# Two-by-two block product with seven multiplications for the first query/key slab and the first value slab, with the attention start-up reordered around it

A Trainium2 kernel in Tile, reviewed for correctness before it was run.

## The reference

~~~python
import math
import jax, jax.numpy as jnp
from jax import lax
import numpy as np
D_MODEL = 1024
BATCH = 1
SEQ = 512
DEPTH = 2
N_MIXERS = 2
N_CONV = (DEPTH + 1) // 2
N_ATTN = DEPTH // 2
CONV_WIDTH = 31
N_HEADS = 8
HEAD_DIM = D_MODEL // (2 * N_HEADS)
V_DIM = 2 * HEAD_DIM
Q_BLOCK = 128
NUM_BUCKETS = 32
MAX_EXACT = NUM_BUCKETS // 2
MAX_DISTANCE = 128
D_FF = int(math.ceil(8 * D_MODEL / 3 / 256) * 256)
PLE_DIM = 256
EPS = 1e-6
kernel_name = "hybrid_conformer_diffattn_trunk"
def rms_norm(x, g):
    xf = x.astype(jnp.float32)
    y = xf * lax.rsqrt(jnp.mean(xf * xf, axis=-1, keepdims=True) + EPS)
    return (y * g.astype(jnp.float32)).astype(x.dtype)
def layer_norm(x, g, b):
    xf = x.astype(jnp.float32)
    mu = jnp.mean(xf, axis=-1, keepdims=True)
    xc = xf - mu
    var = jnp.mean(xc * xc, axis=-1, keepdims=True)
    y = xc * lax.rsqrt(var + EPS) * g.astype(jnp.float32) + b.astype(jnp.float32)
    return y.astype(x.dtype)
def conformer_conv(x, w_pw1, b_pw1, dw_w, dw_b, ln_g, ln_b, w_pw2, b_pw2):
    a = x @ w_pw1 + b_pw1
    u = a[..., :D_MODEL] * jax.nn.sigmoid(a[..., D_MODEL:])
    u = lax.conv_general_dilated(
        u, dw_w[:, None, :].astype(u.dtype), window_strides=(1,),
        padding=[(CONV_WIDTH - 1, 0)],
        dimension_numbers=("NWC", "WIO", "NWC"),
        feature_group_count=D_MODEL) + dw_b
    u = jax.nn.silu(layer_norm(u, ln_g, ln_b))
    return u @ w_pw2 + b_pw2
def t5_bucket(dist):
    n = jnp.maximum(dist, 0)
    is_small = n < MAX_EXACT
    nf = jnp.maximum(n, 1).astype(jnp.float32)
    large = MAX_EXACT + (jnp.log(nf / MAX_EXACT) / math.log(MAX_DISTANCE / MAX_EXACT)
                         * (NUM_BUCKETS - MAX_EXACT)).astype(jnp.int32)
    large = jnp.minimum(large, NUM_BUCKETS - 1)
    return jnp.where(is_small, n, large)
def diff_attention(x, w_qkv, q_g, k_g, lq1, lk1, lq2, lk2, sub_g, w_o, rel_bias, lambda_init):
    B, S, _ = x.shape
    qkv = x @ w_qkv
    q, k, v = jnp.split(qkv, 3, axis=-1)
    q = rms_norm(q.reshape(B, S, N_HEADS, 2, HEAD_DIM), q_g) * (HEAD_DIM ** -0.5)
    k = rms_norm(k.reshape(B, S, N_HEADS, 2, HEAD_DIM), k_g)
    v = v.reshape(B, S, N_HEADS, V_DIM)
    q = jnp.transpose(q, (0, 2, 3, 1, 4))
    k = jnp.transpose(k, (0, 2, 3, 1, 4))
    v = jnp.transpose(v, (0, 2, 1, 3))
    lam = (jnp.exp(jnp.sum(lq1.astype(jnp.float32) * lk1.astype(jnp.float32)))
           - jnp.exp(jnp.sum(lq2.astype(jnp.float32) * lk2.astype(jnp.float32)))
           + lambda_init)
    n_blk = S // Q_BLOCK
    qb = jnp.moveaxis(q.reshape(B, N_HEADS, 2, n_blk, Q_BLOCK, HEAD_DIM), 3, 0)
    k_pos = jnp.arange(S, dtype=jnp.int32)
    def block(args):
        q_blk, bi = args
        q_pos = bi * Q_BLOCK + jnp.arange(Q_BLOCK, dtype=jnp.int32)
        dist = q_pos[:, None] - k_pos[None, :]
        bias = jnp.transpose(rel_bias[t5_bucket(dist)], (2, 0, 1)).astype(jnp.float32)
        logits = jnp.einsum('bhcqd,bhckd->bhcqk', q_blk, k).astype(jnp.float32)
        logits = logits + bias[None, :, None]
        logits = jnp.where(dist >= 0, logits, -jnp.inf)
        probs = jax.nn.softmax(logits, axis=-1)
        w = probs[:, :, 0] - lam * probs[:, :, 1]
        return jnp.einsum('bhqk,bhkd->bhqd', w.astype(v.dtype), v)
    outs = lax.map(block, (qb, jnp.arange(n_blk, dtype=jnp.int32)))
    o = jnp.transpose(outs, (1, 0, 3, 2, 4)).reshape(B, S, N_HEADS, V_DIM)
    o = rms_norm(o, sub_g) * (1.0 - lambda_init)
    return o.reshape(B, S, N_HEADS * V_DIM) @ w_o
def swiglu(x, w_gate, w_up, w_down):
    return (jax.nn.silu(x @ w_gate) * (x @ w_up)) @ w_down
def setup_inputs(seed: int = 0) -> dict:
    key = jax.random.key(seed)
    ks = iter(jax.random.split(key, 64))
    f32 = jnp.float32
    def nrm(shape, scale):
        return jax.random.normal(next(ks), shape, f32) * scale
    def gain(shape):
        return 1.0 + nrm(shape, 0.05)
    D = D_MODEL
    return {
        "x": nrm((BATCH, SEQ, D), 1.0),
        "p": nrm((DEPTH, BATCH, SEQ, PLE_DIM), 1.0),
        "conv_norm_g": gain((N_CONV, D)),
        "conv_w_pw1": nrm((N_CONV, D, 2 * D), D ** -0.5),
        "conv_b_pw1": nrm((N_CONV, 2 * D), 0.02),
        "conv_dw_w": nrm((N_CONV, CONV_WIDTH, D), CONV_WIDTH ** -0.5),
        "conv_dw_b": nrm((N_CONV, D), 0.02),
        "conv_ln_g": gain((N_CONV, D)),
        "conv_ln_b": nrm((N_CONV, D), 0.02),
        "conv_w_pw2": nrm((N_CONV, D, D), D ** -0.5),
        "conv_b_pw2": nrm((N_CONV, D), 0.02),
        "attn_norm_g": gain((N_ATTN, D)),
        "attn_w_qkv": nrm((N_ATTN, D, 3 * D), D ** -0.5),
        "attn_q_norm_g": gain((N_ATTN, HEAD_DIM)),
        "attn_k_norm_g": gain((N_ATTN, HEAD_DIM)),
        "attn_lambda_q1": nrm((N_ATTN, HEAD_DIM), 0.1),
        "attn_lambda_k1": nrm((N_ATTN, HEAD_DIM), 0.1),
        "attn_lambda_q2": nrm((N_ATTN, HEAD_DIM), 0.1),
        "attn_lambda_k2": nrm((N_ATTN, HEAD_DIM), 0.1),
        "attn_sub_norm_g": gain((N_ATTN, V_DIM)),
        "attn_w_o": nrm((N_ATTN, D, D), D ** -0.5),
        "rel_bias": nrm((NUM_BUCKETS, N_HEADS), 0.5),
        "ffn_norm_g": gain((DEPTH, D)),
        "ffn_w_gate": nrm((DEPTH, D, D_FF), D ** -0.5),
        "ffn_w_up": nrm((DEPTH, D, D_FF), D ** -0.5),
        "ffn_w_down": nrm((DEPTH, D_FF, D), D_FF ** -0.5),
        "ple_norm_g": gain((DEPTH, D)),
        "ple_w_gate": nrm((DEPTH, D, D), D ** -0.5),
        "ple_w_proj": nrm((DEPTH, PLE_DIM, D), PLE_DIM ** -0.5),
    }
def reference(x, p, conv_norm_g, conv_w_pw1, conv_b_pw1, conv_dw_w, conv_dw_b, conv_ln_g,
              conv_ln_b, conv_w_pw2, conv_b_pw2, attn_norm_g, attn_w_qkv, attn_q_norm_g,
              attn_k_norm_g, attn_lambda_q1, attn_lambda_k1, attn_lambda_q2, attn_lambda_k2,
              attn_sub_norm_g, attn_w_o, rel_bias, ffn_norm_g, ffn_w_gate, ffn_w_up, ffn_w_down,
              ple_norm_g, ple_w_gate, ple_w_proj):
    h = x
    for i in range(DEPTH):
        j = i // N_MIXERS
        if i % N_MIXERS == 0:
            u = rms_norm(h, conv_norm_g[j])
            h = h + conformer_conv(u, conv_w_pw1[j], conv_b_pw1[j], conv_dw_w[j], conv_dw_b[j],
                                   conv_ln_g[j], conv_ln_b[j], conv_w_pw2[j], conv_b_pw2[j])
        else:
            lambda_init = 0.8 - 0.6 * math.exp(-0.3 * i)
            u = rms_norm(h, attn_norm_g[j])
            h = h + diff_attention(u, attn_w_qkv[j], attn_q_norm_g[j], attn_k_norm_g[j],
                                   attn_lambda_q1[j], attn_lambda_k1[j], attn_lambda_q2[j],
                                   attn_lambda_k2[j], attn_sub_norm_g[j], attn_w_o[j],
                                   rel_bias, lambda_init)
        u = rms_norm(h, ffn_norm_g[i])
        h = h + swiglu(u, ffn_w_gate[i], ffn_w_up[i], ffn_w_down[i])
        gate = jax.nn.sigmoid(rms_norm(h, ple_norm_g[i]) @ ple_w_gate[i])
        h = h + gate * (p[i] @ ple_w_proj[i])
    return h
_drawn_inputs = setup_inputs
def setup_inputs(seed=0):
    import zlib
    import numpy as np
    out = dict(_drawn_inputs(seed))
    spreads = {}
    factors = {'conv_b_pw1': 3.077,
     'conv_ln_b': 3.371,
     'attn_q_norm_g': 3.123,
     'attn_k_norm_g': 3.233,
     'attn_lambda_k1': 2.939,
     'attn_lambda_k2': 4.573,
     'attn_sub_norm_g': 2.749,
     'ple_norm_g': 5.69}
    for name, (base, spread) in spreads.items():
        noise = np.random.default_rng([zlib.crc32(name.encode()), seed]).standard_normal(out[name].shape)
        drawn = base * np.exp(spread * noise) if base else spread * noise
        out[name] = __import__('jax').numpy.asarray(drawn.astype(out[name].dtype))
    for name, factor in factors.items():
        out[name] = (out[name] * factor).astype(out[name].dtype)
    return out
~~~

## The kernel before

This version passed the check below.

Parts that the change does not touch are left out, as marked.

~~~python
import math
from functools import partial
from contextlib import ExitStack, nullcontext
import numpy as np
import concourse.bass as bass
import concourse.tile as tile
from concourse import mybir
from concourse._compat import with_exitstack
from concourse.masks import make_identity
F32 = mybir.dt.float32
F32R = mybir.dt.float32r
AF = mybir.ActivationFunctionType
ALU = mybir.AluOpType
AX = mybir.AxisListType
PSUM = bass.MemoryType.PSUM
DRAM = bass.MemoryType.DRAM
P = 128
S = 512
D = 1024
NC = D // P
NH = 8
DH = 64
KW = 31
DFF = 2816
FC = DFF // P
PARTS = [(0, 6), (6, 8), (14, 8)]
EPS = 1e-6
LAMBDA_INIT = 0.8 - 0.6 * math.exp(-0.3 * 1)
NEG = -1.0e30
RW = 640
VEC = {}
_at = 0
for _n, _c in (
    ("conv_g", 8), ("b_pw1", 16), ("dw_b", 8), ("ln_g", 8), ("ln_b", 8), ("b_pw2", 8),
    ("attn_g", 8), ("ffn_g0", 8), ("ffn_g1", 8), ("ple_g0", 8), ("ple_g1", 8),
    ("sub_g", 1), ("q_g", 1), ("k_g", 1),
):
    VEC[_n] = (_at, _c)
    _at += _c
NV = _at
SHIFT = 1
WARM = 9
ALONE = (7,)
CUTS = 2
LO_ON_POOL = (2, 4, 6)
PE_TAPS = (0, 0, 0, 0, 0, 0, 0, 4)
POOL_TAPS = (10, 0, 11, 0, 11, 0, 0, 7)
PHASED = (1, 3, 5, 6)
BETWEEN = ((), (0,), (), (1, 2), (), (3, 4), (), (5,))
BEHIND = ((), (), (), (), (), (), (), (6,))
NPH = 4
FG = P // NPH
LAGS = (KW + NPH - 2) // NPH + 1
LEAD = LAGS - 1
TAPS = []
for _c in range(NC):
    if _c in PHASED:
        TAPS += [(_c, g, m) for g in range(NPH) for m in (0, 4)] + [(_c, None, LAGS - 1)]
    else:
        TAPS += [(_c, j) for j in range(0, PE_TAPS[_c], 4)]
KDUP = "G"
HALVES = slice(0, DH), slice(DH, P)
LT = 2
LA = 4
PACK = True
OPS_AT = (1, 2, 4, 5)
HOOKS = {5: (None,), 6: (1, 3), 7: (0, 2, 4, 5)}
HT = S // 2
PACE1 = ("","s","ss","","","","","","","S","S","Ss","","Sss","sSss","sss","s")
GLO = 1
QKV = (("q", 0, (0, 0, 0, 0)), ("v", 0, (1, 1, 1, 2)), ("q", 1, (1, 1, 1, 2)), ("q", 2, (1, 1, 2, 1)), ("v", 1, (1, 1, 2, 2)), ("q", 3, (1, 1, 1, 1)))
PROJ1 = 16 + 2 + 8 + 2 * FC + 3 * NC + 8 + 4 * len(QKV)
@with_exitstack
def trunk(ctx, tc, xT, xtok, pT, wts, diag, dww, vec, rel, onehot, lamv, out):
    nc = tc.nc
    V, A, G, T = nc.vector, nc.scalar, nc.gpsimd, nc.tensor
    pool = ctx.enter_context(tc.tile_pool(name="sb", bufs=1))
    psum = ctx.enter_context(tc.tile_pool(name="ps", bufs=1, space=PSUM))
    dram = ctx.enter_context(tc.tile_pool(name="dr", bufs=1, space=DRAM))
    uid = [0]
    def sb(shape, tag, bufs, dt=F32):
        uid[0] += 1
        return pool.tile(shape, dt, tag=tag, name=f"{tag}_{uid[0]}", bufs=bufs)
    def ps(tag, bufs, shape=(P, S)):
        uid[0] += 1
        return psum.tile(list(shape), F32, tag=tag, name=f"{tag}_{uid[0]}", bufs=bufs)
    mm = lambda: ps("mm", 4)
    sc = lambda: ps("sc", 2)
    tp = lambda: ps("tp", 2)
    wk = lambda dt=F32, shape=(P, S): sb(list(shape), "wk", 4, dt)
    big = lambda dt=F32, shape=(P, S): sb(list(shape), "big", 5, dt)
    f = lambda ap: ap.bitcast(F32)
    vt = sb([P, 480], "vec", 1)[:, :NV]
    nc.scalar.dma_start(vt, vec)
    def col(name, i=0):
        a, _ = VEC[name]
        return vt[:, a + i : a + i + 1]
    ident = sb([P, P], "ident", 1)
    make_identity(nc, ident)
    ones_r = sb([P, P], "ones", 1, F32R)
    ones = f(ones_r)
    powers = sb([P, 2 * P], "mhalf", 1)
    mhalf, meps = powers[:, :8], powers[:, 8:16]
    V.memset(mhalf, -0.5)
    V.memset(meps, DH * EPS)
    t = wk()[:, 0:P]
    h = [sb([P, S], f"h{c}", 1) for c in range(NC)]
    V.memset(t, 1.0)
    V.tensor_copy(ones_r, t)
    t = tp()
    for k in range(WARM):
        T.matmul(t[:, 0:P], ident, ones, start=True, stop=True)
    wnext = [0]
    loaded = [None]
    def weight(n=1024, pieces=1, between=(), eng=V, after=(None, None), home=None, parts=None, bufs=1):
        i = wnext[0]
        wnext[0] += 1
        raw = sb([P, 1024], *(home or ("wraw", 2)))
        hi = sb([P, 1024], *((parts[0], bufs) if parts else ("whi", 4)), F32R)
        lo = sb([P, 1024], *((parts[1], bufs) if parts else ("wlo", 4)), F32R)
        for k in range(pieces):
            cut = slice(k * n // pieces, (k + 1) * n // pieces)
            loaded[0] = nc.sync.dma_start(raw[:, cut], wts[i, :, cut])
            if k < len(between):
                between[k]()
            with tc.issue_after(after[1].ins) if after[1] else nullcontext():
                A.copy(hi[:, cut], raw[:, cut])
            with tc.issue_after(after[0].ins) if after[0] else nullcontext():
                eng.tensor_tensor(lo[:, cut], raw[:, cut], f(hi[:, cut]), ALU.subtract)
        return hi, lo
    def mm3(acc, a, b, first, last, **kw):
        (ah, al), (bh, bl) = a, b
        T.matmul(acc, al, bh, start=first, stop=False, **kw)
        T.matmul(acc, ah, bh, start=False, stop=False, **kw)
        return T.matmul(acc, ah, bl, start=False, stop=last, **kw)
    def weight_in_h(i, c):
        raw = sb([P, 1024], "wraw", 2)
        nc.sync.dma_start(raw, wts[i])
        parts = [], []
        for k in range(2):
            cut = slice(k * S, (k + 1) * S)
            hi, lo = (sb([P, S], f"h{c + 2 * j + k}", 1, F32R) for j in range(2))
            A.copy(hi, raw[:, cut])
            V.tensor_tensor(lo, raw[:, cut], f(hi), ALU.subtract)
            parts[0].append(hi)
            parts[1].append(lo)
        return parts
    def wpart(w, k):
        return tuple(
            t[k // 4][:, (k % 4) * P : (k % 4 + 1) * P] if isinstance(t, list) else t[:, k * P : (k + 1) * P] for t in w
        )
    def both(t):
        return t[:, 0], t[:, 1]
    def row_sums(t):
        s = sb([P, P // 2], "r8", 2)[:, :4]
        V.tensor_reduce(out=s, in_=t.rearrange("p (b k) -> p b k", b=4), op=ALU.add, axis=AX.X)
        return s
    def split_scaled(src, scale, hi, lo):
        A.activation(hi, src, AF.Copy, scale=scale)
        V.scalar_tensor_tensor(lo, src, scale, f(hi), ALU.mult, ALU.subtract)
    class Norm:
        def __init__(self, g, acc_engine=None):
# ... lines 163 to 165 left out
        def split(self, c, home=None):
            hi, lo = home or both(sb([P, 2, S], f"A{c}", 1, F32R))
            split_scaled(h[c], col(self.g, c), hi, lo)
            self.u.append((hi, lo))
        def chunk(self, c):
            self.split(c)
            if c == 0:
                self.acc = sb([P, S], "acc", 1)
                A.activation(self.acc, h[c], AF.Square)
            else:
                sq = wk()
                self.square = A.activation(sq, h[c], AF.Square)
                self.last = self.eng.tensor_tensor(self.acc, self.acc, sq, ALU.add)
        def factors_of(self, sums):
            self.dg = diagonal(rsqrt_cols(sums, 4, 1.0 / D))
        def columns(self):
            t = tp()
            for b in range(4):
                cut = slice(b * P, (b + 1) * P)
                T.transpose(t[:, cut], self.acc[:, cut], ident)
            return rsqrt_cols(row_sums(t), 4, 1.0 / D)
        def diagonal(self):
            r = self.columns()
            rh = sb([P, P // 2], "r8", 2, F32R)[:, :4]
            rl = sb([P, P // 2], "v8", 2)[:, :4]
            V.tensor_copy(rh, r)
            V.tensor_tensor(rl, r, f(rh), ALU.subtract)
            self.dg = diagonal(f(rh), F32R), diagonal(rl, F32R)
        def rows(self):
            r = sb([P, S], "rb", 1)
            self.spread = spread(self.dg)
            last_rows[0] = A.copy(r, self.spread)
            return r
        def scale_again(self):
            u, late = [], []
            with tc.manual_schedule(engines={V.engine, A.engine}):
                for c in range(NC):
                    t = wk()
                    V.scalar_tensor_tensor(t, h[c], col(self.g, c), self.spread, ALU.mult, ALU.mult)
                    if late:
                        V.tensor_tensor(*late.pop(), ALU.subtract)
                    hi, lo = both(sb([P, 2, S], f"A{c}", 1, F32R))
                    self.last_hi = A.copy(hi, t)
                    if c in LO_ON_POOL:
                        self.pool_lo = G.tensor_tensor(lo, t, f(hi), ALU.subtract)
                    else:
                        late.append((lo, t, f(hi)))
# ... lines 213 to 216 left out
    last_pow = [None]
    def rsqrt_cols(src, n, inv):
        v = sb([P, P // 2], "v8", 2)[:, :8]
        last_v[0] = V.tensor_scalar(v[:, :n], src, inv, EPS, ALU.mult, ALU.add)
# ... lines 221 to 254 left out
    def load(c):
        nc.sync.dma_start(h[c], xT[c])
    def fetch(i, cut, eng=nc.sync):
        return eng.dma_start(raws[i][:, cut], wts[i, :, cut])
    fetch(1, pieces[0], nc.scalar)
# ... lines 260 to 291 left out
    with tc.manual_schedule(engines={V.engine, A.engine}):
# ... lines 293 to 310 left out
        norm.factors_of(sums_x)
    def pfeatures(layer, parts):
        for k, (hi, lo) in enumerate(parts):
            raw = sb([P, 1024], "wraw", 2)[:, :S]
# ... lines 315 to 319 left out
    last_product = [None]
    def project(ph, m, w, o, step=lambda: None, gate=nullcontext):
        acc = mm()
        for k in range(2):
# ... lines 324 to 330 left out
    PAD = KW - 1
# ... lines 332 to 362 left out
    def phased_in(c, src):
        d = dram.tile([P, S], F32, tag=f"pi{c}", name=f"pi{c}")
# ... lines 365 to 409 left out
    def phased_out(c):
        o = big()
        A.copy(o, accs[c])
        d = dram.tile([P, S], F32, tag=f"po{c}", name=f"po{c}")
# ... lines 414 to 613 left out
    sums["mean"] = tp()
    def turned_blocks(t, src):
        for b in range(4):
            cut = slice(b * P, (b + 1) * P)
# ... lines 618 to 652 left out
    z = []
    def rest(c):
        return V.tensor_tensor(z[c][1], y[c], f(z[c][0]), ALU.subtract)
    with tc.manual_schedule(engines={V.engine, A.engine}):
# ... lines 657 to 677 left out
        for c in range(3, NC + 1):
# ... lines 679 to 686 left out
            if c == 3:
                third = lo, hi
    def linear(n_in, src, consume, group0=1, before=None, after=None, split={}, home=None, given={}, at={}):
        m = 0
        while m < NC:
# ... lines 692 to 728 left out
    class Operands:
        def __init__(self, norm, spare):
# ... lines 731 to 736 left out
            self.at = {n: [None] * 4 for n in ("B11", "B21", "B22", "T1", "T2", "T3", "T4")}
        def chunk(self, k, rb):
            ub = sb([P, 2, S], "B6", 1)
            u1, u2 = both(ub)
# ... lines 741 to 762 left out
    class Unit:
        def __init__(self, n, first, raws):
            self.n, self.first = n, first
            self.raws = raws
# ... lines 767 to 769 left out
        def load(self):
# ... lines 771 to 776 left out
            self.s3 = sb([P, 2, S], f"A{6 + self.n % 2}", 1)[:, 0]
        def two(self, src, a, b):
            hi, lo = sb([P, 2, S], "whi", 4, F32R), sb([P, 2, S], "wlo", 4, F32R)
            A.copy(hi, src)
            V.tensor_tensor(lo, src, f(hi), ALU.subtract)
            for j, n in enumerate((a, b)):
                self.w[n] = hi[:, j], lo[:, j]
        def prep(self, step):
            (r0, r1), s, s3 = self.raw, self.sums, self.s3
            if step == 0:
# ... lines 787 to 807 left out
            else:
                self.two(r1, "S4", "A22")
        def product(self, acc, w, b, first):
            for k in range(4):
                cut = slice(k * P, (k + 1) * P)
# ... lines 813 to 848 left out
    class Up(Unit):
        def start(self):
            self.out = wk(), wk()
            self.done = [0, 0]
        def ready(self, j, k):
            o, g = self.out[j], self.gate.out[j]
            cut = slice(k * HT, (k + 1) * HT)
            if j == 1:
                V.tensor_tensor(o[:, cut], self.a[:, :HT] if k == 0 else o[:, cut], g[:, cut], ALU.mult)
            self.done[j] += 1
            if self.done[j] < 2:
# ... lines 860 to 862 left out
            hid = both(sb([P, 2, S], f"B{self.at + j}", 1, F32R))
            A.copy(hid[0], o)
            V.tensor_tensor(hid[1], o, f(hid[0]), ALU.subtract)
            self.hid[self.at + j] = hid
    def ffn(norm, after, spare):
        rb = None
        ops = Operands(norm, spare)
        def units(n, hid):
            us = []
            for i in range(0, n, 2):
                g, u = Gate(2 * (i // 2), i == 0, "A"), Up(2 * (i // 2) + 1, False, "wraw")
                g.hid = hid
                u.gate, u.at, u.hid = g, i, hid
# ... lines 876 to 879 left out
        def run(us):
            for n, x in enumerate(us):
                last = us[n - 1] if n else None
                nxt = us[n + 1] if n + 1 < len(us) else None
                x.start()
                if nxt:
# ... lines 886 to 890 left out
                if nxt:
                    nxt.prep(1)
                if last:
                    last.p(4)
                x.p(6)
                if nxt:
                    nxt.prep(2)
                if last:
                    last.p(3)
                x.p(5)
                if nxt:
# ... lines 902 to 908 left out
        us = None
        for at, (f0, n) in enumerate(PARTS):
            if us:
                run(us)
# ... lines 913 to 915 left out
            for i in range(0 if us else n):
                wg, wu = weight(), weight()
                pg, pu = mm(), mm()
                for k in range(NC):
                    mm3(pg, wpart(wg, k), norm.u[k], k == 0, k == NC - 1)
                if rb is None:
                    norm.diagonal()
                for k in range(NC):
                    mm3(pu, wpart(wu, k), norm.u[k], k == 0, k == NC - 1)
                if rb is None:
                    rb = norm.rows()
                tg, tu = big(), big()
                V.tensor_tensor(tg, pg, rb, ALU.mult)
                A.activation(tg, tg, AF.Silu)
                V.tensor_tensor(tu, pu, rb, ALU.mult)
                V.tensor_tensor(tu, tu, tg, ALU.mult)
                hl = sb([P, 2, S], f"B{i}", 1, F32R)
                A.copy(hl[:, 0], tu)
                V.tensor_tensor(hl[:, 1], tu, f(hl[:, 0]), ALU.subtract)
                hid.append((hl[:, 0], hl[:, 1]))
                if i in OPS_AT:
                    ops.chunk(OPS_AT.index(i), rb)
            def add(m, acc):
                V.tensor_tensor(h[m], acc, h[m], ALU.add)
                if at == len(PARTS) - 1:
                    after.chunk(m)
            hooks = {}
            if at < len(PARTS) - 1:
                n2 = PARTS[at + 1][1]
                now = wnext[0]
                wnext[0] += NC
                us = units(n2, [None] * n2)
                end = wnext[0]
                wnext[0] = now
                x = us[0]
                for m, steps in HOOKS.items():
                    hooks[m] = partial(lambda steps: [x.load() if k is None else x.prep(k) for k in steps], steps)
            linear(n, hid, add, 2, at=hooks)
            if hooks:
                wnext[0] = end
    def ple(norm, pp, after, last_cuts=1):
        def sums(m, cuts=1):
            w = weight()
            for i in range(cuts):
                cut = slice(i * S // cuts, (i + 1) * S // cuts)
                acc = mm()[:, cut]
                for k in range(NC):
                    mm3(acc, wpart(w, k), tuple(t[:, cut] for t in norm.u[k]), k == 0, k == NC - 1)
                yield m, acc, cut
        def gate(m, acc, cut):
            t = big()[:, cut]
            V.tensor_tensor(t, acc, rb[:, cut], ALU.mult)
            A.activation(t, t, AF.Sigmoid)
            V.tensor_tensor(t, t, pp[m][:, cut], ALU.mult)
            V.tensor_tensor(h[m][:, cut], h[m][:, cut], t, ALU.add)
            after(m, cut)
        first = list(sums(0))
        norm.diagonal()
        second = list(sums(1))
        rb = norm.rows()
        for part in first + second:
            gate(*part)
        for m in range(2, NC):
            for part in sums(m, last_cuts if m == NC - 1 else 1):
                gate(*part)
    def spare0():
        pairs = {1: ("C5", 2), 2: ("C5", 2), 3: ("C4", 2)}
        def uppers(k):
            if k == 0:
                return sb([P, S], "wth", 2, F32R), sb([P, S], "wtl", 2, F32R)
            return both(sb([P, 2, S], *pairs[k], F32R))
        return tops(lambda k: f"C{k}"), uppers, lowers
    n2 = Norm("ple_g0")
    ffn(norm, n2, spare0)
    norm = Norm("attn_g")
    ple(n2, pp, lambda m, cut: norm.chunk(m))
    rl = sb([33, NH], "big", 5)
    V.memset(rl, 1.0)
    oh = sb([33, RW], "C0", 2)
    with tc.issue_after(n2.square.ins):
        nc.scalar.dma_start(rl[0:32, :], rel)
        nc.scalar.dma_start(oh, onehot)
    brow = sb([NH, RW], "C1", 2)
    for k in range(2):
        t = tp()
        T.matmul(t[0:NH, 0 : RW // 2], rl, oh[:, k * (RW // 2) : (k + 1) * (RW // 2)], start=True, stop=True)
        V.tensor_copy(brow[:, k * (RW // 2) : (k + 1) * (RW // 2)], t[0:NH, 0 : RW // 2])
    scr = dram.tile([NH, RW], F32, tag="scr", name="scr")
    nc.scalar.dma_start(scr, brow)
    def bias(hd):
        b = sb([P, S], "bias", 2)
        nc.scalar.dma_start(b, bass.AP(scr.tensor, scr.offset + hd * RW, [[1, P], [1, S]]))
        return b
    lv = wk(F32, (P, 4, DH))
    nc.scalar.dma_start(lv, bass.AP(lamv.tensor, lamv.offset, [[0, P], [DH, 4], [1, DH]]))
    V.tensor_tensor(lv[:, 0:2], lv[:, 0:2], lv[:, 2:4], ALU.mult)
    lam = powers[:, 16:24]
    V.tensor_reduce(out=lam[:, 0:2], in_=lv[:, 0:2], op=ALU.add, axis=AX.X)
    A.activation(lam[:, 0:2], lam[:, 0:2], AF.Exp)
    V.tensor_tensor(lam[:, 2:3], lam[:, 1:2], lam[:, 0:1], ALU.subtract)
    V.tensor_scalar(lam[:, 3:4], lam[:, 2:3], -LAMBDA_INIT, None, ALU.add)
    mlam = lam[:, 3:4]
    gains = lam[:, 4:6]
    V.tensor_scalar(gains[:, 0:1], col("k_g"), float(DH) ** 0.5, None, ALU.mult)
    V.tensor_scalar(gains[:, 1:2], col("sub_g"), (1.0 - LAMBDA_INIT) * math.sqrt(P), None, ALU.mult)
    u = norm.u
    rcol = [None]
    def slab(n=0):
        ws = [weight(eng=G if i < n else V) for i in range(4)]
        return [
            tuple(t[:, j * S : (j + 1) * S] for t in ws[k])
            for k in range(4)
            for j in range(2)
        ]
    def tokens(ws, tb, between=()):
        acc = mm()
        for k in range(NC):
            a = tuple(t[:, tb * P : (tb + 1) * P] for t in u[k])
            mm3(acc, a, ws[k], k == 0, k == NC - 1)
            if k < len(between) and between[k]:
                between[k]()
        if rcol[0] is None:
            r = sb([P, 4], "rcol", 1)
            V.tensor_copy(r, norm.columns())
            rcol[0] = r
        return acc, rcol[0][:, tb : tb + 1]
    val = {}
    def values(s, ws, tb, between):
        acc, r = tokens(ws, tb, between)
        if tb % 2 == 0:
            val[s, tb // 2] = sb([P, 2, S], f"B{2 * s + tb // 2}", 1)
        A.activation(val[s, tb // 2][:, tb % 2], acc, AF.Copy, scale=r)
    qk = {}
    def unit(pair, ws, tb, between):
        if tb == 0:
            qk[pair] = [sb([P, 2, S], f"C{i}", 2, F32R) for i in range(6)]
            for c in range(2):
                with tc.issue_after(n2.last.ins):
                    G.memset(f(qk[pair][4 + c][HALVES[1 - c]]), 0.0)
        acc, r = tokens(ws, tb, between)
        q, sq = big(), wk()
        A.activation(sq, acc, AF.Square, scale=r)
        A.activation(q, acc, AF.Copy, scale=r)
        rs = sb([P, P // 2], "r8", 2)[:, :8]
        V.tensor_reduce(out=rs, in_=sq.rearrange("p (g d) -> p g d", g=8), op=ALU.add, axis=AX.X)
        G.tensor_tensor(rs, rs, meps, ALU.add)
        G.tensor_tensor(rs, rs, mhalf, ALU.pow)
        q3 = q.rearrange("p (g d) -> p g d", g=8)
        G.tensor_tensor(q3, q3, rs.unsqueeze(2).to_broadcast([P, 8, DH]), ALU.mult)
        return pair, tb, q
    def unit_end(pair, tb, q):
        t = tp()
        for i in range(4):
            turned[0] = T.transpose(t[:, i * P : (i + 1) * P], q[:, i * P : (i + 1) * P], ident)
        t4 = t.rearrange("p (h c t) -> p h c t", h=2, c=2)
        cut = slice(tb * P, (tb + 1) * P)
        qs, ks, kl = qk[pair][0:2], qk[pair][2:4], qk[pair][4:6]
        qg, kg = col("q_g"), gains[:, 0:1]
        for c in range(2):
            own, other = HALVES[c], HALVES[1 - c]
            A.activation(qs[c][own, :, cut], t4[own, :, 0], AF.Copy, scale=qg[own])
            A.activation(ks[c][own, :, cut], t4[own, :, 1], AF.Copy, scale=kg[own])
            if KDUP == "A":
                A.activation(ks[c][other, :, cut], t4[own, :, 1], AF.Copy, scale=kg[own])
            else:
                G.tensor_copy(ks[c][other, :, cut], f(ks[c][own, :, cut]))
        for c in range(2):
            own, other = HALVES[c], HALVES[1 - c]
            V.scalar_tensor_tensor(
                qs[c][other, :, cut], t4[own, :, 0], qg[own], f(qs[c][own, :, cut]), ALU.mult, ALU.subtract)
            V.scalar_tensor_tensor(
                kl[c][own, :, cut], t4[own, :, 1], kg[own], f(ks[c][own, :, cut]), ALU.mult, ALU.subtract)
    last_block = [None, None]
    late_e = {}
    turned = [None]
    last_score = [None]
    biases = {}
    stats = {}
    state = {}
    def stage_s(hd, qb):
        if qb == 0:
            biases[hd] = bias(hd)
        b = biases[hd]
        n = (qb + 1) * P
        brev = bass.AP(b.tensor, b.offset + (S - 1) - (S - n), [list(b.ap[0]), [-1, n]])
        qs, ks, kl = qk[hd // 2][0:2], qk[hd // 2][2:4], qk[hd // 2][4:6]
        i = hd % 2
        if qb == 0:
            stats[hd] = sb([P, 4, 6], "st", 2)
        es, st = [], stats[hd][:, qb]
        for c in range(2):
            cut = slice(qb * P, (qb + 1) * P)
            if not PACK or n > S // 2:
                acc = sc()
            elif c == 0:
                both = sc()
                acc = both[:, : S // 2]
            else:
                acc = both[:, S // 2 :]
            first = T.matmul(acc[:, :n], qs[c][:, i, cut], ks[c][:, i, 0:n], start=True, stop=False)
            if c == 0 or n > S // 2:
                last_score[0] = first
            T.matmul(acc[:, :n], qs[c][:, i, cut], kl[c][:, i, 0:n], start=False, stop=True)
            if c and hd >= NH - 2:
                k = 2 * (hd % 2) + qb % 2
                if k // 2 not in late_e:
                    late_e[k // 2] = sb([P, 2, S], f"C{k // 2}", 2, F32R)
                e = f(late_e[k // 2])[:, k % 2]
            elif c:
                e = sb([P, S], ("acc", "rb")[qb % 2], 1)
            else:
                e = big()
            V.tensor_tensor_reduce(
                out=e[:, :n], in0=acc[:, :n], in1=brev, scale=-1.0, scalar=3.0e38,
                op0=ALU.add, op1=ALU.min, accum_out=st[:, c : c + 1],
            )
            A.activation(e[:, :n], e[:, :n], AF.Exp, scale=-1.0, bias=st[:, c : c + 1], accum_out=st[:, 2 + c : 3 + c])
            es.append(e)
        V.reciprocal(st[:, 4:5], st[:, 3:4])
        V.scalar_tensor_tensor(st[:, 5:6], st[:, 4:5], mlam, st[:, 2:3], ALU.mult, ALU.mult)
        last_block[0] = V.scalar_tensor_tensor(es[0][:, :n], es[1][:, :n], st[:, 5:6], es[0][:, :n], ALU.mult, ALU.add)
        state[hd, qb] = es[0]
    def stage_t(hd, qb):
# ... lines 1139 to 1141 left out
        for k in range(qb + 1):
            T.transpose(t[:, k * P : (k + 1) * P], w_[:, k * P : (k + 1) * P], ident)
        wt_ = sb([P, S], ("wth", "wtl")[qb % 2], 2)
        last_block[1] = A.copy(wt_[:, :n], t[:, :n])
        state[hd, qb] = wt_
    oacc = {}
    osb = {}
    def stage_a(hd, qb):
        if qb == 0:
            oacc[hd] = mm()
        own = slice(qb * P, (qb + 1) * P)
        for k in range(qb + 1):
            T.matmul(
                oacc[hd][:, own], state[hd, qb][:, k * P : (k + 1) * P],
                val[hd // 4, k // 2][:, k % 2, (hd % 4) * P : (hd % 4 + 1) * P], start=(k == 0), stop=(k == qb),
            )
        if qb % 2 == 1:
            if qb == 1:
                osb[hd] = sb([P, S], f"D{hd % 6}", 1)
            two = slice((qb - 1) * P, (qb + 1) * P)
            V.tensor_copy(osb[hd][:, two], oacc[hd][:, two])
        if qb == 3:
            o_ = osb[hd]
            rs = sb([P, P // 2], "r8", 2)[:, :8]
            e0 = sb([P, 4], "r0", 1)
            A.activation(e0, stats[hd][:, :, 2], AF.Square, scale=math.sqrt(P * EPS))
            sq = wk()
            for k in range(4):
                cut = slice(k * P, (k + 1) * P)
                A.activation(sq[:, cut], o_[:, cut], AF.Square, accum_out=rs[:, k : k + 1])
            G.tensor_tensor(rs[:, 0:4], rs[:, 0:4], e0, ALU.add)
            G.tensor_tensor(rs[:, 0:4], rs[:, 0:4], mhalf[:, 0:4], ALU.pow)
            rs = rs[:, 0:4]
            o3 = o_.rearrange("p (g d) -> p g d", g=4)
            G.tensor_tensor(o3, o3, rs.unsqueeze(2).to_broadcast([P, 4, P]), ALU.mult)
    ot = {}
    def stage_o(hd):
        t = tp()
        for i in range(4):
            T.transpose(t[:, i * P : (i + 1) * P], osb[hd][:, i * P : (i + 1) * P], ident)
        hi, lo = both(sb([P, 2, S], f"A{hd}", 1, F32R))
        split_scaled(t, gains[:, 1:2], hi, lo)
        ot[hd] = (hi, lo)
    todo = [(hd, qb) for hd in range(NH) for qb in range(4)]
    todo.append(todo.pop(todo.index((NH - 2, 3))))
    todo.append(todo.pop(todo.index((NH - 1, 3))))
    stages = []
    for n in range(len(todo) + LA):
        for stage, at in ((stage_s, n), (stage_a, n - LA), (stage_t, n - LT)):
            if 0 <= at < len(todo):
                stages.append((n, partial(stage, *todo[at])))
    taken = [0]
    def take(blocks):
        taken[0] += blocks
        got = [s for n, s in stages if n < taken[0]]
        del stages[: len(got)]
        return got
    rest = [dram.tile([P, S], F32, tag=f"rest{c}", name=f"rest{c}") for c in range(NC)]
    def back(chunks):
        for c in chunks:
            h[c] = sb([P, S], f"h{c}", 1)
            nc.sync.dma_start(h[c], rest[c])
    waiting = None
    for what, at, pace in QKV:
        ws = slab(GLO if at > 0 else 0)
        for tb in range(4):
            between = take(pace[tb])
            between += [None] * (6 - len(between))
            if waiting:
                between.append(partial(unit_end, *waiting))
                waiting = None
            if what == "v":
                values(at, ws, tb, between)
            else:
                waiting = unit(at, ws, tb, between)
            if (what, at, tb) == ("q", 0, 1):
                ph = pfeatures(1, [both(sb([P, 2, S], t, 1, F32R)) for t in ("B4", "B5")])
            elif (what, at, tb) == ("q", 0, 2):
                n = wnext[0]
                wnext[0] = PROJ1
                pw = [weight(parts=("B6", "B7"))]
                wnext[0] = n
            elif (what, at) == ("v", 0):
                for c in (2 * tb, 2 * tb + 1):
                    nc.sync.dma_start(rest[c], h[c])
            elif (what, at, tb) == ("q", 2, 1):
                pw.append(weight_in_h(PROJ1 + 1, 0))
            elif (what, at, tb) == ("q", 2, 2):
                w_o1 = weight_in_h(PROJ1 + 3, 4)
            elif (what, at, tb) == ("q", 3, 1):
                wnext[0] = PROJ1 + 2
                w_o0 = weight(parts=("B0", "B1"))
                wnext[0] = PROJ1 + 4
    unit_end(*waiting)
    done, steps = [0], [0]
    def step():
        steps[0] += 1
        if stages:
            n, s = stages.pop(0)
            s()
        else:
            n = 99
        while done[0] < NH and n >= todo.index((done[0], 3)) + LA + 4 and steps[0] > max(4 * done[0] + 3, 3 * done[0] + 6):
            stage_o(done[0])
            done[0] += 1
    pp = []
    order = [(stage_s, 6, 1), (stage_a, 5, 1), (stage_t, 5, 3), (stage_a, 5, 2), (stage_s, 6, 2),
             (stage_s, 7, 0), (stage_s, 7, 1), (stage_a, 5, 3), (stage_t, 6, 0), (stage_a, 6, 0), (stage_t, 6, 1)]
    rank = {at: i for i, at in enumerate(order)}
    stages.sort(key=lambda s: rank.get((s[1].func, *s[1].args), len(order)))
    products = [0]
    def spaced():
        products[0] += 1
        for kind in PACE1[products[0]]:
            with tc.issue_after(last_product[0].ins) if kind == "S" else nullcontext():
                step()
    def gate():
        return tc.issue_after(last_score[0].ins) if products[0] > 8 else nullcontext()
    step()
    for m in range(NC):
        if m % 2 == 0:
            o2 = sb([P, 2, S], f"C{m // 2 + 2}", 2)
        with tc.issue_after(turned[0].ins) if m == 3 else nullcontext():
            pp.append(project(ph, m, pw[m // 4], o2[:, m % 2], spaced, gate))
    def heads_until(k):
        while done[0] <= k:
            step()
    norm = Norm("ffn_g1")
    back(range(4))
    def add_attn(m, acc):
        if m == 0:
            back(range(4, NC))
        V.tensor_tensor(h[m], acc, h[m], ALU.add)
        norm.chunk(m)
    order = {m: last_block for m in (2, 3, 4, 5)}
    linear(NC, ot, add_attn, 2, heads_until, step, split=order, given={0: w_o0, 1: w_o1})
    def spare1():
        def uppers(k):
            if k == 0:
                return sb([P, S], "wth", 2, F32R), sb([P, S], "wtl", 2, F32R)
            return [sb([P, S], f"D{2 * (k - 1) + j}", 1, F32R) for j in range(2)]
        homes = (("C0", "C0"), ("C1", "C1"), ("C2", "C3"), ("C4", "C5"))
        return tops(lambda k: homes[k]), uppers, lowers
    n2 = Norm("ple_g1")
    ffn(norm, n2, spare1)
    def store(m, cut):
        nc.sync.dma_start(out[m][:, cut], h[m][:, cut])
    ple(n2, pp, store, CUTS)
def _stationary(w):
    k, n = w.shape
# ... lines 1292 to 1305 left out
def _layout(a):
# ... lines 1307 to 1315 left out
    def ffn(i):
        g, u = _stationary(a["ffn_w_gate"][i]), _stationary(a["ffn_w_up"][i])
        r = []
        for f0, n in PARTS:
# ... lines 1320 to 1322 left out
            for c in range(f0 + plain, f0 + n, 2):
                r += [g[c], g[c + 1], u[c], u[c + 1]]
            r += list(pad(_stationary(a["ffn_w_down"][i][f0 * P : (f0 + n) * P])))
        return r
    tiles += proj(0)
    tiles += list(_stationary(a["conv_w_pw2"][0]))
    tiles += ffn(0)
    tiles += list(_stationary(a["ple_w_gate"][0]))
    qkv = a["attn_w_qkv"][0]
    for what, at, _ in QKV:
        if what == "v":
            slab = qkv[:, 2 * D + at * S : 2 * D + (at + 1) * S]
        else:
# ... lines 1336 to 1338 left out
            slab = np.concatenate(cols, 1)
        tiles += list(_moving(slab))
    tiles += proj(1)
    tiles += list(_stationary(a["attn_w_o"][0]))
    tiles += ffn(1)
    tiles += list(_stationary(a["ple_w_gate"][1]))
    dw = a["conv_dw_w"][0].reshape(KW, NC, P)
    diag = np.zeros((len(TAPS), P, 4, P), dw.dtype)
    f = np.arange(FG)
    for i, (c, *at) in enumerate(TAPS):
        if c not in PHASED:
            for k in range(min(4, PE_TAPS[c] - at[0])):
# ... lines 1351 to 1353 left out
        for k in range(4):
            g, m = (k, m0) if g0 is None else (g0, m0 + k)
            for a_ in range(NPH):
                for b_ in range(NPH):
# ... lines 1358 to 1362 left out
    vecs = {
        "conv_g": a["conv_norm_g"][0], "b_pw1": a["conv_b_pw1"][0], "dw_b": a["conv_dw_b"][0],
        "ln_g": a["conv_ln_g"][0], "ln_b": a["conv_ln_b"][0], "b_pw2": a["conv_b_pw2"][0],
        "attn_g": a["attn_norm_g"][0], "ffn_g0": a["ffn_norm_g"][0], "ffn_g1": a["ffn_norm_g"][1],
        "ple_g0": a["ple_norm_g"][0], "ple_g1": a["ple_norm_g"][1], "sub_g": a["attn_sub_norm_g"][0],
        "q_g": np.tile(a["attn_q_norm_g"][0], 2), "k_g": np.tile(a["attn_k_norm_g"][0], 2),
# ... lines 1369 to 1382 left out
def kernel(**inputs):
# ... lines 1384 to 1387 left out
    ins = {
        k: nc.dram_tensor(f"in_{k}", v.shape, mybir.dt.from_np(v.dtype), kind="ExternalInput").ap()
        for k, v in arrays.items()
    }
    out = nc.dram_tensor("out_t", (NC, P, S), F32, kind="ExternalOutput").ap()
# ... lines 1393 to 1398 left out
~~~

## The change

The first q/k slab and the first value slab share the same normalised tokens, so the two projections are treated as one 2x2 block product: token halves by contraction halves by column halves. Winograd's form needs seven block products instead of eight. The token-side sums are formed while the layer-0 gate finishes, and the weight-side sums are formed in place on GpSimd. Heads 0 and 1 are interleaved so that attention can start on tokens 0 to 255 before the second half is ready, and the bias table set-up moves ahead of the gate.

~~~diff
--- before.py
+++ after.py
@@ -67,9 +67,9 @@
 HOOKS = {5: (None,), 6: (1, 3), 7: (0, 2, 4, 5)}
 HT = S // 2
 PACE1 = ("","s","ss","","","","","","","S","S","Ss","","Sss","sSss","sss","s")
 GLO = 1
-QKV = (("q", 0, (0, 0, 0, 0)), ("v", 0, (1, 1, 1, 2)), ("q", 1, (1, 1, 1, 2)), ("q", 2, (1, 1, 2, 1)), ("v", 1, (1, 1, 2, 2)), ("q", 3, (1, 1, 1, 1)))
+QKV = (("q", 0, ()), ("v", 0, ()), ("q", 1, (1, 1, 2, 2)), ("q", 2, (1, 1, 2, 1)), ("v", 1, (1, 1, 2, 2)), ("q", 3, (1, 1, 1, 1)))
 PROJ1 = 16 + 2 + 8 + 2 * FC + 3 * NC + 8 + 4 * len(QKV)
 @with_exitstack
 def trunk(ctx, tc, xT, xtok, pT, wts, diag, dww, vec, rel, onehot, lamv, out):
     nc = tc.nc
@@ -987,9 +987,45 @@
         return tops(lambda k: f"C{k}"), uppers, lowers
     n2 = Norm("ple_g0")
     ffn(norm, n2, spare0)
     norm = Norm("attn_g")
-    ple(n2, pp, lambda m, cut: norm.chunk(m))
+    mixed = [None] * 4
+    def token_sums(k):
+        g1, g2 = col("attn_g", k), col("attn_g", k + 4)
+        u2 = big()
+        A.activation(u2, h[k + 4], AF.Copy, scale=g2)
+        t = sb([P, 4, HT], f"B{k % 2}", 1)
+        V.scalar_tensor_tensor(t[:, 0], h[k][:, HT:], g1, u2[:, HT:], ALU.mult, ALU.add)
+        V.scalar_tensor_tensor(t[:, 1], h[k][:, :HT], g1, t[:, 0], ALU.mult, ALU.subtract)
+        V.tensor_tensor(
+            t[:, 2:4], t[:, 1:2].to_broadcast([P, 2, HT]), u2.rearrange("p (j t) -> p j t", j=2), ALU.add)
+        if k < 3:
+            tags = ("C0", "C1"), ("C2", "C3"), ("C4", "C5")
+            parts = [tuple(sb([P, 4, HT], x, 2, F32R) for x in tags[k])]
+        else:
+            parts = [tuple(sb([P, 2, HT], x, 2, F32R) for x in ("wth", "wtl")) for _ in range(2)]
+        n = 4 // len(parts)
+        for i, (hi, lo) in enumerate(parts):
+            A.copy(hi, t[:, i * n : (i + 1) * n])
+        for i, (hi, lo) in enumerate(parts):
+            V.tensor_tensor(lo, t[:, i * n : (i + 1) * n], f(hi), ALU.subtract)
+        mixed[k] = [(parts[i // n][0][:, i % n], parts[i // n][1][:, i % n]) for i in range(4)]
+    W = {}
+    def load_block(n, i, tags):
+        W[n] = []
+        for k, tag in enumerate(tags):
+            raw = sb([P, 1024], *tag)
+            nc.sync.dma_start(raw, wts[i + k])
+            W[n].append(raw)
+    SLABS = PROJ1 - 4 * len(QKV)
+    def after_gate(m, cut):
+        norm.chunk(m)
+        if m > 3:
+            token_sums(m - 4)
+        at = {1: ("11", SLABS, ("B2", "B3")), 3: ("21", SLABS + 2, ("B4", "B5")), 5: ("12", SLABS + 4, ("B6", "B7"))}
+        if m in at:
+            n, i, tags = at[m]
+            load_block(n, i, [(t, 1) for t in tags])
     rl = sb([33, NH], "big", 5)
     V.memset(rl, 1.0)
     oh = sb([33, RW], "C0", 2)
     with tc.issue_after(n2.square.ins):
@@ -1001,8 +1037,11 @@
         T.matmul(t[0:NH, 0 : RW // 2], rl, oh[:, k * (RW // 2) : (k + 1) * (RW // 2)], start=True, stop=True)
         V.tensor_copy(brow[:, k * (RW // 2) : (k + 1) * (RW // 2)], t[0:NH, 0 : RW // 2])
     scr = dram.tile([NH, RW], F32, tag="scr", name="scr")
     nc.scalar.dma_start(scr, brow)
+    ple(n2, pp, after_gate)
+    load_block("22", SLABS + 6, [("wraw", 2)] * 2)
+    wnext[0] = SLABS + 8
     def bias(hd):
         b = sb([P, S], "bias", 2)
         nc.scalar.dma_start(b, bass.AP(scr.tensor, scr.offset + hd * RW, [[1, P], [1, S]]))
         return b
@@ -1026,37 +1065,47 @@
             tuple(t[:, j * S : (j + 1) * S] for t in ws[k])
             for k in range(4)
             for j in range(2)
         ]
+    def factors():
+        if rcol[0] is None:
+            r = sb([P, 4], "rcol", 1)
+            V.tensor_copy(r, norm.columns())
+            rcol[0] = r
     def tokens(ws, tb, between=()):
         acc = mm()
         for k in range(NC):
             a = tuple(t[:, tb * P : (tb + 1) * P] for t in u[k])
             mm3(acc, a, ws[k], k == 0, k == NC - 1)
             if k < len(between) and between[k]:
                 between[k]()
-        if rcol[0] is None:
-            r = sb([P, 4], "rcol", 1)
-            V.tensor_copy(r, norm.columns())
-            rcol[0] = r
         return acc, rcol[0][:, tb : tb + 1]
     val = {}
     def values(s, ws, tb, between):
         acc, r = tokens(ws, tb, between)
         if tb % 2 == 0:
             val[s, tb // 2] = sb([P, 2, S], f"B{2 * s + tb // 2}", 1)
         A.activation(val[s, tb // 2][:, tb % 2], acc, AF.Copy, scale=r)
     qk = {}
+    def open_pair(pair):
+        qk[pair] = [sb([P, 2, S], f"C{i}", 2, F32R) for i in range(6)]
+        for c in range(2):
+            with tc.issue_after(n2.last.ins):
+                G.memset(f(qk[pair][4 + c][HALVES[1 - c]]), 0.0)
     def unit(pair, ws, tb, between):
         if tb == 0:
-            qk[pair] = [sb([P, 2, S], f"C{i}", 2, F32R) for i in range(6)]
-            for c in range(2):
-                with tc.issue_after(n2.last.ins):
-                    G.memset(f(qk[pair][4 + c][HALVES[1 - c]]), 0.0)
+            open_pair(pair)
         acc, r = tokens(ws, tb, between)
-        q, sq = big(), wk()
-        A.activation(sq, acc, AF.Square, scale=r)
-        A.activation(q, acc, AF.Copy, scale=r)
+        return unit_norm(pair, tb, acc, r)
+    def unit_norm(pair, tb, acc, r):
+        sq = wk()
+        if r is None:
+            q = acc
+            A.activation(sq, q, AF.Square)
+        else:
+            q = big()
+            A.activation(sq, acc, AF.Square, scale=r)
+            A.activation(q, acc, AF.Copy, scale=r)
         rs = sb([P, P // 2], "r8", 2)[:, :8]
         V.tensor_reduce(out=rs, in_=sq.rearrange("p (g d) -> p g d", g=8), op=ALU.add, axis=AX.X)
         G.tensor_tensor(rs, rs, meps, ALU.add)
         G.tensor_tensor(rs, rs, mhalf, ALU.pow)
@@ -1182,8 +1231,10 @@
         hi, lo = both(sb([P, 2, S], f"A{hd}", 1, F32R))
         split_scaled(t, gains[:, 1:2], hi, lo)
         ot[hd] = (hi, lo)
     todo = [(hd, qb) for hd in range(NH) for qb in range(4)]
+    for i, at in enumerate([(0, 0), (0, 1), (1, 0), (1, 1), (0, 2), (0, 3), (1, 2), (1, 3)]):
+        todo[i] = at
     todo.append(todo.pop(todo.index((NH - 2, 3))))
     todo.append(todo.pop(todo.index((NH - 1, 3))))
     stages = []
     for n in range(len(todo) + LA):
@@ -1200,40 +1251,119 @@
     def back(chunks):
         for c in chunks:
             h[c] = sb([P, S], f"h{c}", 1)
             nc.sync.dma_start(h[c], rest[c])
-    waiting = None
-    for what, at, pace in QKV:
+    waiting = []
+    def ends():
+        got = [partial(unit_end, *w) for w in waiting]
+        waiting.clear()
+        return got
+    def block_pair():
+        forms = {}
+        def form(n, src):
+            forms[n] = []
+            for raw in src:
+                hi, lo = sb([P, 1024], "whi", 4, F32R), sb([P, 1024], "wlo", 4, F32R)
+                A.copy(hi, raw)
+                V.tensor_tensor(lo, raw, f(hi), ALU.subtract)
+                forms[n] += [(hi[:, j * S : (j + 1) * S], lo[:, j * S : (j + 1) * S]) for j in range(2)]
+        def sums_of(out, a, b, op):
+            for o, x, y_ in zip(out, a, b):
+                G.tensor_tensor(o, x, y_, op)
+        halves = slice(0, HT), slice(HT, S)
+        at = {
+            "A11": [tuple(t[:, halves[0]] for t in u[k]) for k in range(4)],
+            "A12": [tuple(t[:, halves[0]] for t in u[k + 4]) for k in range(4)],
+            "A22": [tuple(t[:, halves[1]] for t in u[k + 4]) for k in range(4)],
+        }
+        for i, n in enumerate(("S1", "S2", "S4", "S3")):
+            at[n] = [mixed[k][i] for k in range(4)]
+        def product(acc, a, b, j, first, between=()):
+            between = list(between)
+            cut = slice(j * P, (j + 1) * P)
+            for k in range(4):
+                mm3(acc, tuple(t[:, cut] for t in at[a][k]), forms[b][k], first and k == 0, k == 3, skip_group_check=True)
+                if between:
+                    between.pop(0)()
+            for step in between:
+                step()
+        for c in range(NC):
+            nc.sync.dma_start(rest[c], h[c])
+        open_pair(0)
+        r = lambda tb: rcol[0][:, tb : tb + 1]
+        form("1", W["11"])
+        sums_of(W["11"], W["12"], W["11"], ALU.subtract)
+        a, x, y_, p1, p5, u2 = ([None] * 2 for _ in range(6))
+        for j in range(2):
+            a[j] = mm()
+            product(a[j], "A11", "1", j, True)
+        form("2", W["21"])
+        sums_of(W["12"], W["22"], W["12"], ALU.subtract)
+        for j in range(2):
+            x[j] = mm()
+            product(x[j], "A12", "2", j, True)
+            if j == 0:
+                factors()
+                for i in range(2):
+                    p1[i] = big()
+                    A.activation(p1[i], a[i], AF.Copy, scale=r(i))
+            V.scalar_tensor_tensor(p1[j], x[j], r(j), p1[j], ALU.mult, ALU.add)
+            waiting.append(unit_norm(0, j, p1[j], None))
+        form("5", W["11"])
+        sums_of(W["11"], W["11"], W["22"], ALU.subtract)
+        for j in range(2):
+            y_[j] = mm()
+            product(y_[j], "S1", "5", j, True)
+            p5[j] = sb([P, S], f"D{2 + j}", 1)
+            A.activation(p5[j], y_[j], AF.Copy, scale=r(2 + j))
+        form("6", W["11"])
+        sums_of(W["11"], W["11"], W["21"], ALU.add)
+        for j in range(2):
+            product(a[j], "S2", "6", j, False, ends() if j == 0 else take(1))
+            u2[j] = sb([P, S], f"D{4 + j}", 1)
+            A.activation(u2[j], a[j], AF.Copy, scale=r(j))
+        form("3", W["22"])
+        val[0, 0] = sb([P, 2, S], "B0", 1)
+        for j in range(2):
+            product(y_[j], "S4", "3", j, False, take(1 if j == 0 else 0))
+            V.scalar_tensor_tensor(val[0, 0][:, j], y_[j], r(j), u2[j], ALU.mult, ALU.add)
+        form("7", W["12"])
+        val[0, 1] = sb([P, 2, S], "B1", 1)
+        for j in range(2):
+            product(a[j], "S3", "7", j, False)
+            V.scalar_tensor_tensor(val[0, 1][:, j], a[j], r(2 + j), p5[j], ALU.mult, ALU.add)
+        form("4", W["11"])
+        for j in range(2):
+            product(a[j], "A22", "4", j, False, take(1))
+            waiting.append(unit_norm(0, 2 + j, a[j], r(2 + j)))
+    block_pair()
+    for what, at, pace in QKV[2:]:
         ws = slab(GLO if at > 0 else 0)
         for tb in range(4):
-            between = take(pace[tb])
+            between = (ends() if len(waiting) > 1 else []) + take(pace[tb])
             between += [None] * (6 - len(between))
-            if waiting:
-                between.append(partial(unit_end, *waiting))
-                waiting = None
+            between += ends()
             if what == "v":
                 values(at, ws, tb, between)
             else:
-                waiting = unit(at, ws, tb, between)
-            if (what, at, tb) == ("q", 0, 1):
+                waiting.append(unit(at, ws, tb, between))
+            if (what, at, tb) == ("q", 1, 0):
                 ph = pfeatures(1, [both(sb([P, 2, S], t, 1, F32R)) for t in ("B4", "B5")])
-            elif (what, at, tb) == ("q", 0, 2):
+            elif (what, at, tb) == ("q", 1, 1):
                 n = wnext[0]
                 wnext[0] = PROJ1
                 pw = [weight(parts=("B6", "B7"))]
                 wnext[0] = n
-            elif (what, at) == ("v", 0):
-                for c in (2 * tb, 2 * tb + 1):
-                    nc.sync.dma_start(rest[c], h[c])
             elif (what, at, tb) == ("q", 2, 1):
                 pw.append(weight_in_h(PROJ1 + 1, 0))
             elif (what, at, tb) == ("q", 2, 2):
                 w_o1 = weight_in_h(PROJ1 + 3, 4)
             elif (what, at, tb) == ("q", 3, 1):
                 wnext[0] = PROJ1 + 2
                 w_o0 = weight(parts=("B0", "B1"))
                 wnext[0] = PROJ1 + 4
-    unit_end(*waiting)
+    for end in ends():
+        end()
     done, steps = [0], [0]
     def step():
         steps[0] += 1
         if stages:
~~~

## The check

The check is the build for the chip, then a run in the instruction-level simulator with its race detector on. The run must end, and the outputs must be finite and agree with the reference within bounds. The ways it can end:

A. it passes
B. a data race: two accesses to the same memory (SBUF, PSUM or DRAM) that nothing orders, a PSUM bank conflict among them
C. a semaphore race: a wait that different increments can meet, or an increment or clear that is not ordered with a wait and can change what the wait sees
D. deadlock or hang: instructions wait on each other for ever, whether the build finds the cycle, the simulator stops, or the run times out
E. NaN or inf turns up in an output or on the way
F. wrong values: finite, but they differ from the reference by more than the check allows
G. a read of memory that was never written or still holds another tile's data, or an access out of bounds
H. the build refuses the kernel: no space, an operand or instruction that the hardware rules do not allow, or a check of the builder such as low-precision accumulation
I. the chip stops the program with an error

## The review, before the run

**Algebra.** `token_sums` gives t0 = A21+A22 = S1, t1 = A11−S1 = −S2, t2 = −S2+A12 = S4 and t3 = −S2+A22 = A11−A21 = S3. This matches the order `("S1", "S2", "S4", "S3")`.

On the weight side, `W["11"]` goes B11, T1 = B12−B11, T1−B22 = −T2, then −T2+B21 = −T4. `W["12"]` becomes B22−B12 = T3. The two negatives in product "6" cancel.
- `a` holds P1, then P1+P6 (U2), then U2+P7 (U3), then U3−P4 = C21.
- `y_` holds P5, then P5+P3.
- C11 = P1+P2, C12 = U2+P5+P3 and C22 = U3+P5, each with the row factor of its own token block: `r(j)` or `r(2 + j)`.

All four blocks are right.

**Weight indices.** `len(QKV)` is still 6, so `SLABS` is the old start of the q0 slab. Blocks 11, 21, 12 and 22 are at +0, +2, +4 and +6. `wnext[0] = SLABS + 8` resumes at q1, and `_layout` still iterates over all of QKV.

**PSUM.** `mm` has 4 slots: a0, a1, x0, x1. y0 and y1 take the x slots once `V.scalar_tensor_tensor(p1[j], x[j], ...)` has read them. `oacc` also uses `mm`, but `block_pair` takes only four blocks (n = 0..3) and `stage_a` begins at n = 4, so no fifth tile is requested.

Continuing a sum with start=False after ScalarE has read it is legal here, where every matmul of `product` carries `skip_group_check=True`. The Trainium skill's PSUM page allows a synchronised read of a partial sum, and such reads leave the written-bits alone. No other group opens in those banks. Tile orders the read before the next matmul.

**SBUF slots.**
- C0..C5 (2 each): mixed[0..2] take one slot and qk[0] the other. `oh` and `brow` are finished early, and qk[1] takes the mixed slots after the block.
- wth/wtl (2 each): mixed[3] fills both. Its S1/S2 part ends with product 6, and `stage_t(0,0)` and `stage_t(0,1)` first write during product 4.
- wraw: both slots hold W22 until form "3", and nothing else asks for one before then.
- B0/B1: token sums, then `val`. B2..B7: raw weights, then val[1], `ph` and `pw`, all after their last read.
- `big` (5): at most p1[0] and p1[1], or about four score tiles plus pending q.
- Every tile fits the size its tag already had, so no space is added.

**Order of attention stages.** `ends()` runs in product 6 with j = 0, before the first `take(1)`. Blocks (0,0), (0,1), (1,0) and (1,1) need only tokens 0..255. In q1 at tb 0 the two pending `unit_end` calls come before `stage_s(0,2)`. `between` has at most 7 entries, so the 8-trip loop in `tokens` drops none. The running totals 10, 15, 21 and 25 match the old paces, so the later sorting is unchanged.

**Least trusted place: `stats`, tag "st", bufs 2.** With heads 0 and 1 interleaved, `stage_s(2,0)` is at n = 8, while stats[0] is last read in `stage_a(0,3)` at n = 9. The slot is therefore wanted before its last reader in code order. That reader is `A.activation(e0, stats[hd][:, :, 2], ...)`. It needs only head 0's scores, finished at n = 5, and the `r0` slot. It does not depend on head 2, so it can be scheduled first. The older code already relies on the same freedom: `norm.chunk(0)` writes A0 (bufs 1) before later gate products have read the previous A0. There is no cycle. stats[3] (n = 12) follows stats[1]'s last read (n = 11).

**In-place GpSimd sums.** Each `sums_of` on `W["11"]` follows the `form` that read the old bytes, and Tile tracks that write after read.

**Reads of unwritten data.** All four quarters of `t` are written. `open_pair` still zeroes the idle halves of kl. `factors()` sets `rcol` before its first use.

**Numerics.** The operands keep three-term hi/lo products. Sums of up to three or four blocks cost a small factor of rounding, and the feed-forward units already use a similar scheme.

Chances: A 83%, B 2%, C 1%, D 6%, E 1%, F 3%, G 1%, H 3%, I 0%.

Forecast: A.

## The result

The version passed the check.

## An earlier try

An earlier version of this change read memory that it had not written, or went out of bounds:

~~~text
RuntimeError: Attempt to read data for sbuf tensor C0_906_5557 (id: 779) accessed memory that's potentially conflicting with
  - C0_376_1976 (line 83, id: 325)
  - C0_901_5520 (line 83, id: 776)
~~~

From that version to this one:

~~~diff
--- before.py
+++ after.py
@@ -1019,34 +1019,34 @@
     SLABS = PROJ1 - 4 * len(QKV)
     def after_gate(m, cut):
         norm.chunk(m)
         if m > 3:
             token_sums(m - 4)
         at = {1: ("11", SLABS, ("B2", "B3")), 3: ("21", SLABS + 2, ("B4", "B5")), 5: ("12", SLABS + 4, ("B6", "B7"))}
         if m in at:
             n, i, tags = at[m]
             load_block(n, i, [(t, 1) for t in tags])
-    ple(n2, pp, after_gate)
-    load_block("22", SLABS + 6, [("wraw", 2)] * 2)
-    wnext[0] = SLABS + 8
     rl = sb([33, NH], "big", 5)
     V.memset(rl, 1.0)
     oh = sb([33, RW], "C0", 2)
     with tc.issue_after(n2.square.ins):
         nc.scalar.dma_start(rl[0:32, :], rel)
         nc.scalar.dma_start(oh, onehot)
     brow = sb([NH, RW], "C1", 2)
     for k in range(2):
         t = tp()
         T.matmul(t[0:NH, 0 : RW // 2], rl, oh[:, k * (RW // 2) : (k + 1) * (RW // 2)], start=True, stop=True)
         V.tensor_copy(brow[:, k * (RW // 2) : (k + 1) * (RW // 2)], t[0:NH, 0 : RW // 2])
     scr = dram.tile([NH, RW], F32, tag="scr", name="scr")
     nc.scalar.dma_start(scr, brow)
+    ple(n2, pp, after_gate)
+    load_block("22", SLABS + 6, [("wraw", 2)] * 2)
+    wnext[0] = SLABS + 8
     def bias(hd):
         b = sb([P, S], "bias", 2)
         nc.scalar.dma_start(b, bass.AP(scr.tensor, scr.offset + hd * RW, [[1, P], [1, S]]))
         return b
     lv = wk(F32, (P, 4, DH))
     nc.scalar.dma_start(lv, bass.AP(lamv.tensor, lamv.offset, [[0, P], [DH, 4], [1, DH]]))
     V.tensor_tensor(lv[:, 0:2], lv[:, 0:2], lv[:, 2:4], ALU.mult)
     lam = powers[:, 16:24]
     V.tensor_reduce(out=lam[:, 0:2], in_=lv[:, 0:2], op=ALU.add, axis=AX.X)
@@ -1323,29 +1323,29 @@
             A.activation(u2[j], a[j], AF.Copy, scale=r(j))
         form("3", W["22"])
         val[0, 0] = sb([P, 2, S], "B0", 1)
         for j in range(2):
             product(y_[j], "S4", "3", j, False, take(1 if j == 0 else 0))
             V.scalar_tensor_tensor(val[0, 0][:, j], y_[j], r(j), u2[j], ALU.mult, ALU.add)
         form("7", W["12"])
         val[0, 1] = sb([P, 2, S], "B1", 1)
         for j in range(2):
-            product(a[j], "S3", "7", j, False, take(1))
+            product(a[j], "S3", "7", j, False)
             V.scalar_tensor_tensor(val[0, 1][:, j], a[j], r(2 + j), p5[j], ALU.mult, ALU.add)
         form("4", W["11"])
         for j in range(2):
-            product(a[j], "A22", "4", j, False)
+            product(a[j], "A22", "4", j, False, take(1))
             waiting.append(unit_norm(0, 2 + j, a[j], r(2 + j)))
     block_pair()
     for what, at, pace in QKV[2:]:
         ws = slab(GLO if at > 0 else 0)
         for tb in range(4):
-            between = take(pace[tb])
+            between = (ends() if len(waiting) > 1 else []) + take(pace[tb])
             between += [None] * (6 - len(between))
             between += ends()
             if what == "v":
                 values(at, ws, tb, between)
             else:
                 waiting.append(unit(at, ws, tb, between))
             if (what, at, tb) == ("q", 1, 0):
                 ph = pfeatures(1, [both(sb([P, 2, S], t, 1, F32R)) for t in ("B4", "B5")])
             elif (what, at, tb) == ("q", 1, 1):
~~~

## Why

**Order of attention against the projections.** This is where the earlier try broke.
- In that version `block_pair` had taken blocks n = 0..3. At q1, tb 0, the list was `between = take(pace[tb])` with `between += ends()` at the end.
- Block n = 4 is `(0, 2)`, so `stage_s(0, 2)` was written before the two pending `unit_end` calls that fill tokens 256..511 of pair 0.
- Tile orders by code. A read written before its producer gets no wait on it, and the later write merely waits for the read.

The tool's names fit. Counting `sb` and `ps` calls back from `C0_906`, taken as `open_pair(0)`'s first tile `qk[0][0]`, gives `lv` 905, two `tp` tiles 904 and 903, `brow` 902 and `oh` 901.
- Block (0, 2) reads elements 256..383 on all 128 partitions of that tile.
- `oh` is `[33, RW]` with RW = 640, so it covers partitions 0..32 there. The older `C0_376` can own the rest.

Now `between = (ends() if len(waiting) > 1 else []) + take(pace[tb])` puts both `unit_end` calls first. With one pending entry it stays last, which is enough:
- At q1, tb 3, blocks n = 8 and 9 are (2, 0) and (2, 1). They need only tb 0 and 1 of pair 1, ended during tb 1 and tb 2.
- (2, 2) is taken in q2 at tb 0, after tb 2 was ended in q1's tb 3.
- (2, 3) is taken at q2 tb 1, after tb 3 was ended at q2 tb 0.

**Which difference cured it.** Three things differ between the tries: this ordering, the move of the bias set-up ahead of `ple`, and two `take(1)` calls moved from product 7 to product 4. Only the first changes whether block (0, 2) follows its producer. No run of any one alone is shown. The set-up move changes which tile held C0 earlier, not when `qk[0]` is filled.

**Statistics slots.** With heads 0 and 1 interleaved, the waiter `stage_s(2, 0)` (n = 8) comes before the holder's last reader, `A.activation(e0, stats[hd][:, :, 2], ...)` in `stage_a(0, 3)` (n = 9). That reader needs only head 0's statistics, finished at n = 5, and the `r0` slot, and can be scheduled first. The build found no cycle. Making that reader depend on a result that needs `stats[2]` would close one (not run).

**PSUM sums.** `a` and `y_` are read in mid-sum and then continued with start=False.
- Each `mm` tile is one full bank. No other group starts in it while it is held, so the written-bits stay set, and Tile orders each read before the next matmul.
- In q1 the interleave keeps `oacc[0]` and `oacc[1]` open together. With the current and the previous token sum that makes four `mm` tiles, exactly the slots.

**Row factors.** Some products mix token halves and some feed both, so the sums in PSUM carry no row factor. The code scales on reading: U2 with `r(j)` for the first half, the continued sum with `r(2 + j)`, P5 copied with `r(2 + j)`, and `y_` (P5+P3) read with `r(j)`. Using one factor for both halves would give wrong values (not run).

**In-place weight sums.** `sums_of(W["11"], W["12"], W["11"], ALU.subtract)` precedes the line that turns `W["12"]` into T3. The forms "5", "6" and "4" read `W["11"]` after its first, second and third update, each before the next one. Swapping a form with its update would use the wrong combination (not run).

**Not settled.** The pass shows the seven-product form stays inside the bounds, not by how much.

## On a chip

A simulator pass leaves the chip's own timing and rounding open; no run on hardware is shown. The unusual PSUM use rests on the Trainium skill's PSUM page: a synchronised read of a partial sum is allowed, VectorE and ScalarE accesses leave the written-bits alone, and `last_mm` has no observable effect, so the continued sums should add there as well.

## The review in hindsight

The forecast was right. The step that decided it was "In q1 at tb 0 the two pending `unit_end` calls come before `stage_s(0,2)`": that is the order the earlier try lacked, though the review gave it one sentence and put its least trust in `stats`. The `stats` argument was sound: it found a slot wanted one block before its last reader in code order and showed that the reader did not depend on the waiter.

One gap is real. The `mm` count stopped at the end of `block_pair`. The interleave also keeps `oacc[0]` and `oacc[1]` open together in q1 beside the token sums, and the review did not count that. It comes to four tiles, so the conclusion stands.

## What to carry to other kernels

When work is put off in a list and mixed with consumers, write out the emitted order at each hand-over and check that every producer call precedes the first consumer that reads its slice. The framework orders accesses by code, so it cannot repair a read written before its write. When heads or blocks are interleaved, recount every rotating tag and the open PSUM sums. Where a slot is wanted before its last reader in code order, show that this reader does not depend on the waiter.
